# A change to a kernel

A Trainium2 kernel in Tile. Each change is traced through the code before it is run; then its result is given, and at the end why.

## The inputs

From the reference program:

~~~python
D_MODEL = 1024
BATCH = 1
SEQ = 1024
DEPTH = 1
N_MIXERS = 2
EPS = 1e-6
N_MEM = 256
MEM_HEADS = 4
MEM_HEAD_DIM = 64
MEM_WIDTH = MEM_HEADS * MEM_HEAD_DIM
MIX_WIDTH = D_MODEL - MEM_WIDTH
ML_HEADS = 4
ML_V_DIM = MIX_WIDTH // ML_HEADS
ML_QK_DIM = ML_V_DIM // 2
ML_CONV = 4
ML_CHUNK = 128
ML_IN_WIDTH = 2 * ML_HEADS * ML_QK_DIM + 2 * MIX_WIDTH + 2 * ML_HEADS + MEM_WIDTH
MLA_HEADS = 12
MLA_NOPE = 64
MLA_ROPE = 32
MLA_V = MIX_WIDTH // MLA_HEADS
MLA_Q_RANK = 384
MLA_KV_RANK = 256
MLA_IN_WIDTH = MLA_Q_RANK + MLA_KV_RANK + MLA_ROPE + MEM_WIDTH
ROPE_THETA = 10000.0
Q_BLOCK = 128
D_FF = 4 * D_MODEL
kernel_name = 'hybrid_mlstm_mla_memory_trunk'
F32 = jnp.float32
_drawn_inputs = setup_inputs
def setup_inputs(seed: int = 0) -> dict:
    key = jax.random.key(seed)
    ks = jax.random.split(key, 32)
    def dense(k, fi, fo):
        return jax.random.normal(k, (fi, fo), F32) * (fi ** -0.5)
    def gain(k, *shape):
        return 1.0 + 0.02 * jax.random.normal(k, shape, F32)
    x = jax.random.normal(ks[0], (BATCH, SEQ, D_MODEL), F32)
    mem = jax.random.normal(ks[1], (BATCH, N_MEM, D_MODEL), F32)
    positions = (jax.random.randint(ks[2], (BATCH, 1), 0, 1024, dtype=jnp.int32)
                 + jnp.arange(SEQ, dtype=jnp.int32)[None, :])
    return {
        'x': x,
        'mem': mem,
        'positions': positions,
        'mem_norm': gain(ks[3], D_MODEL),
        'w_mem_kv': dense(ks[4], D_MODEL, 2 * MEM_WIDTH),
        'norm_mix0': gain(ks[5], D_MODEL),
        'w_in0': dense(ks[6], D_MODEL, ML_IN_WIDTH),
        'b_igate0': 0.1 * jax.random.normal(ks[7], (ML_HEADS,), F32),
        'b_fgate0': jnp.linspace(3.0, 6.0, ML_HEADS, dtype=F32) + 0.1 * jax.random.normal(ks[8], (ML_HEADS,), F32),
        'w_conv0': jax.random.normal(ks[9], (ML_CONV, 2 * ML_HEADS * ML_QK_DIM), F32) * (ML_CONV ** -0.5),
        'w_hnorm0': gain(ks[10], ML_HEADS, ML_V_DIM),
        'w_out0': dense(ks[11], D_MODEL, D_MODEL),
        'norm_ffn0': gain(ks[12], D_MODEL),
        'w_ff1_0': dense(ks[13], D_MODEL, D_FF),
        'w_ff2_0': dense(ks[14], D_FF, D_MODEL),
        'norm_mix1': gain(ks[15], D_MODEL),
        'w_in1': dense(ks[16], D_MODEL, MLA_IN_WIDTH),
        'w_qnorm1': gain(ks[17], MLA_Q_RANK),
        'w_uq1': dense(ks[18], MLA_Q_RANK, MLA_HEADS * (MLA_NOPE + MLA_ROPE)),
        'w_kvnorm1': gain(ks[19], MLA_KV_RANK),
        'w_ukv1': dense(ks[20], MLA_KV_RANK, MLA_HEADS * (MLA_NOPE + MLA_V)),
        'w_out1': dense(ks[21], D_MODEL, D_MODEL),
        'norm_ffn1': gain(ks[22], D_MODEL),
        'w_ff1_1': dense(ks[23], D_MODEL, D_FF),
        'w_ff2_1': dense(ks[24], D_FF, D_MODEL),
        'final_norm': gain(ks[25], D_MODEL),
    }
def setup_inputs(seed=0):
    import zlib
    import numpy as np
    out = dict(_drawn_inputs(seed))
    spreads = {}
    factors = {'mem_norm': 8.0,
     'norm_mix0': 3.179,
     'b_igate0': 64.0,
     'w_hnorm0': 64.284,
     'norm_ffn0': 11.645,
     'final_norm': 22.371}
    for name, (base, spread) in spreads.items():
        noise = np.random.default_rng([zlib.crc32(name.encode()), seed]).standard_normal(out[name].shape)
        drawn = base * np.exp(spread * noise) if base else spread * noise
        out[name] = __import__('jax').numpy.asarray(drawn.astype(out[name].dtype))
    for name, factor in factors.items():
        out[name] = (out[name] * factor).astype(out[name].dtype)
    return out
~~~

## The kernel

This version passes the check below. Parts that the changes do not touch are left out, as marked.

~~~python
from contextlib import ExitStack
import concourse.bass as bass
import concourse.tile as tile
from concourse import mybir
from concourse.masks import make_identity
from concourse._compat import with_exitstack
F32 = mybir.dt.float32
F32R = mybir.dt.float32r
AF = mybir.ActivationFunctionType
ALU = mybir.AluOpType
AX = mybir.AxisListType
P = 128
D = 1024
KB = D // P
S = 1024
HT = 512
TPH = HT // P
NMEM = 256
H = 4
DK = 96
DV = 192
VA = DV + 2
VCOL = 2 * DV + 4
DFF = 4096
NPAIR = DFF // (2 * P)
NCH = NPAIR // 2
EPS = 1e-6
SQK = 0.25 * DK ** -0.5
SMEM = 64 ** -0.5
@with_exitstack
def trunk_kernel(ctx, tc, a, out):
    nc = tc.nc
    V, A, G, T = nc.vector, nc.scalar, nc.gpsimd, nc.tensor
    const = ctx.enter_context(tc.tile_pool(name="const", bufs=1))
    wpool = ctx.enter_context(tc.tile_pool(name="w", bufs=1))
    qkx = ctx.enter_context(tc.tile_pool(name="qkx", bufs=2))
    cm = ctx.enter_context(tc.tile_pool(name="cm", bufs=2))
    psum = ctx.enter_context(tc.tile_pool(name="ps", bufs=8, space=bass.MemoryType.PSUM))
    dram = ctx.enter_context(tc.tile_pool(name="dr", bufs=2, space=bass.MemoryType.DRAM))
    def ps(name):
        return psum.tile([P, 512], F32, tag="ps", name=name)
    small = const.tile([P, 4 * KB + 32], F32, name="small")
    nc.scalar.dma_start(small[:, :4 * KB + 24], a["cols"])
    ones = const.tile([P, P], F32, name="ones")
    V.memset(ones, 1.0)
    spare = const.tile([P, 1], F32, name="spare")
# ... lines 47 to 50 left out
    ident = const.tile([P, P], F32, name="ident")
    make_identity(nc, ident)
    tri = const.tile([P, P], F32, name="tri")
    G.affine_select(tri, ones, pattern=[[1, P]], compare_op=ALU.is_ge, fill=0.0,
                    base=0, channel_multiplier=-1)
    last = cm.tile([P, P], F32, name="last", bufs=1)
    G.affine_select(last, ones, pattern=[[0, P]], compare_op=ALU.is_ge, fill=0.0,
                    base=-(P - 1), channel_multiplier=1)
    ones_r = cm.tile([P, P], F32R, name="ones_r", bufs=1)
    V.tensor_copy(ones_r, ones)
    mhalf = const.tile([P, 16], F32, name="mhalf")
    V.memset(mhalf, -0.5)
    g_mix, g_mem, g_ffn, g_fin = (small[:, i * KB:(i + 1) * KB] for i in range(4))
    taps = small[:, 4 * KB:4 * KB + 24].rearrange("p (b j) -> p b j", j=4)
    gbias = const.tile([P, 2 * H], F32, name="gbias")
    xa = const.tile([P, 2, KB, HT], F32R, name="xa")
    queue = []
    def first_part_of(dst, src):
        if queue:
            with tc.issue_after(queue.pop()):
                i = A.activation(dst, src, AF.Copy)
            queue.append(i.ins)
        else:
            A.activation(dst, src, AF.Copy)
    def load_w(src, n, name, pool=None, engine=G):
        raw = wpool.tile([P, 512], F32, tag="raw", name=f"r_{name}", bufs=4)
        nc.sync.dma_start(raw[:, :n], src)
        if pool:
            w = pool.tile([P, 2, 2, 512], F32R, tag="hb", name=f"w_{name}", bufs=10)
            w = w[:, :, 0]
        else:
            w = wpool.tile([P, 2, 512], F32R, tag="w", name=f"w_{name}", bufs=5)
        first_part_of(w[:, 0, :n], raw[:, :n])
        i = engine.tensor_tensor(w[:, 1, :n], raw[:, :n], w[:, 0, :n], ALU.subtract)
        if engine is V:
            tc.keep_in_program_order(i)
        return w
    def mm3(out, lh, ll, rh, rl, start, stop, goes_on=False, keep=lambda i: None):
        keep(T.matmul(out, lhsT=lh, rhs=rh, start=start, stop=False, skip_group_check=goes_on))
        keep(T.matmul(out, lhsT=lh, rhs=rl, start=False, stop=False, skip_group_check=goes_on))
        keep(T.matmul(out, lhsT=ll, rhs=rh, start=False, stop=stop, skip_group_check=goes_on))
    def split(hi, lo, src):
        A.activation(hi, src, AF.Copy)
        V.tensor_tensor(lo, src, hi, ALU.subtract)
    def split_scaled(hi, lo, src, col):
        A.activation(hi, src, AF.Copy, scale=col)
        V.scalar_tensor_tensor(lo, src, col, hi, ALU.mult, ALU.subtract)
    def add_square(acc, src, first, nm):
        n = src.shape[-1]
        if first:
            A.activation(acc[:, :n], src, AF.Square)
        else:
            sq = cm.tile([P, HT], F32, tag="tmp", name=f"sq_{nm}")
            A.activation(sq[:, :n], src, AF.Square)
            V.tensor_tensor(acc[:, :n], acc[:, :n], sq[:, :n], ALU.add)
    def rms(acc, n, nm, parts=None):
        nb = n // 32
        p = ps(f"ssq_{nm}")
        if parts:
            split(*parts, acc[:, :n])
            for i in range(2):
                T.matmul(p[:, :n], lhsT=ones_r, rhs=parts[i], start=i == 0, stop=i == 1)
        else:
            T.matmul(p[:, :n], lhsT=ones, rhs=acc[:, :n], start=True, stop=True)
        t = cm.tile([P, HT], F32, tag="tmp", name=f"rt_{nm}")
        V.transpose(t[:, :n], p[:, :n])
        c = cm.tile([P, 2, 16], F32, tag="rms_c", name=f"rc_{nm}")
        tv = t[:, :n].rearrange("p (b i) -> p b i", i=32)
        V.tensor_scalar(c[:, 0, :nb], tv[:, :, 0], 1.0 / D, EPS, ALU.mult, ALU.add)
        G.tensor_tensor(c[:, 1, :nb], c[:, 0, :nb], mhalf[:, :nb], ALU.pow)
        r = cm.tile([P, HT], F32, tag="rms_r", name=f"rr_{nm}")
        V.transpose(r[:, :n], c[:, 1, :nb].unsqueeze(2).broadcast_to([P, nb, 32]))
        return r, c[:, 1, :]
    def fast_rms(sums, n, nm):
        nb = n // 32
        p = ps(f"ssq_{nm}")
        for i, (o, s) in enumerate(sums):
            st["sum_end"] = T.matmul(p[:, :n], lhsT=o, rhs=s, start=i == 0, stop=i == len(sums) - 1).ins
        t = cm.tile([P, HT], F32, tag="tmp", name=f"rt_{nm}")
        V.transpose(t[:, :n], p[:, :n])
        c = cm.tile([P, 88], F32, tag="rms_o", name=f"rc_{nm}")[:, :48].rearrange("p (i b) -> p i b", i=3)
        z, y, u = (c[:, i, :nb] for i in range(3))
        V.tensor_scalar(z, t[:, :n].rearrange("p (b i) -> p b i", i=32)[:, :, 0], 1.0 / D, EPS, ALU.mult, ALU.add)
        A.activation(y, z, AF.Ln)
        st["exp"] = A.activation(y, y, AF.Exp, scale=-0.5).ins
# ... lines 136 to 138 left out
        r = cm.tile([P, HT], F32, tag="rms_r", name=f"rr_{nm}")
        V.transpose(r[:, :n], y.unsqueeze(2).broadcast_to([P, nb, 32]))
        return r
    def rms_cols(c, n, nm):
        nt = n // P
        r = cm.tile([P, TPH], F32, tag="rms_k", name=f"rk_{nm}")
        cv = c[:, :4 * nt].rearrange("p (t q) -> p t q", q=4)
        for q in range(4):
            V.tensor_copy(r[32 * q:32 * q + 32, :nt], cv[32 * q:32 * q + 32, :, q])
        return r
    x1d = dram.tile([2, P, KB, HT], F32, tag="x1d", name="x1d", bufs=1)
    hd = dram.tile([NPAIR, P, 7, HT], F32, tag="hd", name="hd", bufs=1)
    later = []
    def wait(n):
        for _ in range(n):
            yield
    def run(dense, side=(), every=1, finish=True):
        side = iter(side)
        for i, _ in enumerate(dense):
            if i % every == every - 1:
                next(side, None)
            if later:
                later.pop(0)()
        if finish:
            for _ in side:
                pass
    def seq(*gens):
        for g in gens:
            yield from g
    att = ExitStack()
    mem = att.enter_context(tc.tile_pool(name="mem", bufs=1))
    at = att.enter_context(tc.tile_pool(name="at", bufs=1))
    kbd = mem.tile([P, 2, 2, 2 * NMEM], F32R, name="kbd")
    vmem = mem.tile([P, 2, 2, 2, 3, 64], F32R, name="vmem")
    halo = at.tile([P, 6, 3], F32, name="halo")
    whn = at.tile([P, H * DV], F32, name="whn")
    st = {}
    def load_x(h, k):
        raw = wpool.tile([P, HT], F32, tag="xr", name=f"x{h}{k}", bufs=2)
        nc.sync.dma_start(raw, a["xT"][h, :, k])
        if h == 0 and k < 2:
            col = g_mix[:, k:k + 1]
            V.tensor_scalar(xa[:, 0, k], raw, col, None, ALU.mult)
            V.scalar_tensor_tensor(xa[:, 1, k], raw, col, xa[:, 0, k], ALU.mult, ALU.subtract)
        else:
            split_scaled(xa[:, 0, k], xa[:, 1, k], raw, g_mix[:, k:k + 1])
        return raw
    def conv(h, b, qk):
        d = b + b // 3
        raw = qk[:, d]
        acc = at.tile([P, HT], F32, tag="cacc", name=f"ca{h}{b}", bufs=2)
        A.activation(acc, raw, AF.Copy, scale=taps[:, b, 3:4])
        for j in (2, 1, 0):
            n = 3 - j
            V.scalar_tensor_tensor(acc[:, n:], raw[:, :HT - n], taps[:, b, j:j + 1], acc[:, n:], ALU.mult, ALU.add)
            if h > 0:
                V.scalar_tensor_tensor(acc[:, :n], halo[:, b, j:], taps[:, b, j:j + 1], acc[:, :n],
                                       ALU.mult, ALU.add)
        if h == 0:
            V.tensor_copy(halo[:, b], raw[:, HT - 3:])
        th = cm.tile([P, HT], F32, tag="tmp", name=f"ct{h}{b}")
        A.activation(th, acc, AF.Tanh, scale=0.5)
        V.scalar_tensor_tensor(raw, th, 1.0, acc, ALU.add, ALU.mult)
        i = b % 3
        nc.sync.dma_start(qk[32 * i:32 * i + 32, 3 + 4 * (b // 3)], qk[DK:P, d])
    def project_qk(h):
        qk = qkx.tile([P, 8, HT], F32, tag="qk", name=f"qk{h}")
        st["qk", h] = qk
        acc = cm.tile([P, HT], F32, tag="acc", name=f"acc{h}")
        for gs in ([(0, 1)] if h == 0 else [(0,), (1,)]):
            p = {b: ps(f"qk{h}{b}") for g in gs for b in range(3 * g, 3 * g + 3)}
            for k in range(KB):
                if gs[0] == 0 and k == 0:
                    nxt = load_x(h, 0)
                for g in gs:
                    w = load_w(a["w_qk"][g, k], 3 * P, f"qk{h}{g}{k}")
                    if g == 0:
                        cur = nxt
                        if k < KB - 1:
                            nxt = load_x(h, k + 1)
                        if k < KB - 1:
                            add_square(acc, cur, k == 0, f"x{h}{k}")
                        if k == KB - 2:
                            add_square(acc, nxt, False, f"x{h}{k + 1}")
                    for b in range(3):
                        c = slice(b * P, (b + 1) * P)
                        mm3(p[3 * g + b], w[:, 0, c], w[:, 1, c], xa[:, 0, k], xa[:, 1, k], k == 0, k == KB - 1)
                if gs[0] == 0 and k == KB - 2:
                    st["rbc", h], c = rms(acc, HT, f"x{h}")
                    st["rk", h] = rms_cols(c, HT, f"x{h}")
                yield
            for b in p:
                V.tensor_tensor(qk[:, b + b // 3], p[b], st["rbc", h], ALU.mult)
            later.extend([lambda b=b: conv(h, b, qk) for b in p])
    def project_v(h):
        gi = at.tile([P, H, TPH], F32, tag="gi", name=f"gi{h}")
        gf = at.tile([P, H, TPH], F32, tag="gf", name=f"gf{h}")
        vs = []
        for t in range(TPH):
            v = at.tile([P, H, VA], F32, tag="v", name=f"v{h}{t}", bufs=4)
            G.memset(v[:, :, DV:DV + 1], 1.0)
            vs.append(v)
        st["v", h], st["gi", h], st["gf", h] = vs, gi, gf
        for half in range(2):
            pv = [ps(f"v{h}{half}{t}") for t in range(TPH)]
            for k in range(KB):
                w = load_w(a["w_v"][half, k], VCOL, f"v{h}{half}{k}")
                for t in range(TPH):
                    c = slice(t * P, (t + 1) * P)
                    mm3(pv[t][:, :VCOL], xa[:, 0, k, c], xa[:, 1, k, c], w[:, 0, :VCOL], w[:, 1, :VCOL],
                        k == 0, k == KB - 1)
                if k < KB - 1:
                    yield
            for t in range(TPH):
                r = st["rk", h][:, t:t + 1]
                A.activation(vs[t][:, 2 * half:2 * half + 2, :DV],
                             pv[t][:, :2 * DV].rearrange("p (h d) -> p h d", d=DV), AF.Copy, scale=r)
                g = gf if half else gi
                V.scalar_tensor_tensor(g[:, :, t], pv[t][:, 2 * DV:VCOL], r, gbias[:, half * H:half * H + H],
                                       ALU.mult, ALU.add)
            yield
    def project_o(h, nxt=None):
        gs = [at.tile([P, H, DV], F32, tag="g", name=f"g{h}{t}", bufs=4) for t in range(TPH)]
        st["g", h] = gs
        after = []
        hr = at.tile([P, TPH], F32, tag="hr", name=f"hr{h}", bufs=2)
        V.tensor_scalar(hr, st["rk", h], 0.5, None, ALU.mult)
        for half in range(2):
            po = [ps(f"o{h}{half}{t}") for t in range(TPH)]
            for k in range(KB):
                w = load_w(a["w_o"][half, k], 2 * DV, f"o{h}{half}{k}")
                for t in range(TPH):
                    c = slice(t * P, (t + 1) * P)
                    mm3(po[t][:, :2 * DV], xa[:, 0, k, c], xa[:, 1, k, c], w[:, 0, :2 * DV], w[:, 1, :2 * DV],
                        k == 0, k == KB - 1)
                if half and nxt:
                    after.append(lambda k=k: nxt(k))
                    if k >= 3:
                        after.pop(0)()
                if k < KB - 1:
                    yield
            for t in range(TPH):
                gv = gs[t][:, 2 * half:2 * half + 2].rearrange("p h d -> p (h d)")
                A.activation(gv, po[t][:, :2 * DV], AF.Tanh, scale=hr[:, t:t + 1])
                V.scalar_tensor_tensor(gv, gv, 1.0, whn[:, 2 * half * DV:(2 * half + 2) * DV], ALU.add, ALU.mult)
            if half:
                for f in after:
                    f()
            yield
    def project_qmem(h):
        qm = mem.tile([P, 2, 2, HT], F32R, tag="qm", name=f"qm{h}")
        st["qm", h] = qm
        for b in range(2):
            p = ps(f"qm{h}{b}")
            for u in range(2):
                w = load_w(a["w_qm"][b, u], 512, f"qm{h}{b}{u}")
                for kk in range(4):
                    k = 4 * u + kk
                    c = slice(kk * P, (kk + 1) * P)
                    mm3(p, w[:, 0, c], w[:, 1, c], xa[:, 0, k], xa[:, 1, k], k == 0, k == KB - 1)
                if u == 0:
                    yield
            t = at.tile([P, HT], F32, tag="cacc", name=f"qmt{h}{b}", bufs=2)
            V.tensor_tensor(t, p, st["rbc", h], ALU.mult)
            split(qm[:, b, 0], qm[:, b, 1], t)
            yield
    def memory_load():
        xm = qkx.tile([P, KB, 2, NMEM], F32R, tag="qk", name="xm")
        acc = cm.tile([P, HT], F32, tag="acc", name="accm")
        for k in range(KB):
            raw = wpool.tile([P, HT], F32, tag="xr", name=f"xm{k}", bufs=2)
            nc.sync.dma_start(raw[:, :NMEM], a["memT"][:, k])
            split_scaled(xm[:, k, 0], xm[:, k, 1], raw[:, :NMEM], g_mem[:, k:k + 1])
            add_square(acc, raw[:, :NMEM], k == 0, f"m{k}")
            yield
        st["xm"] = xm, acc
    def memory_kv():
        xm, acc = st["xm"]
        zero = at.tile([P, HT], F32, tag="cacc", name="zero", bufs=2)
        V.memset(zero, 0.0)
        pk = []
        for b in range(2):
            p = ps(f"mk{b}")
            pk.append(p)
            for u in range(2):
                w = load_w(a["w_mk"][b, u], 512, f"mk{b}{u}")
                for kk in range(4):
                    k = 4 * u + kk
                    cc = slice(kk * P, (kk + 1) * P)
                    mm3(p[:, :NMEM], w[:, 0, cc], w[:, 1, cc], xm[:, k, 0], xm[:, k, 1], k == 0, k == KB - 1)
                if (b, u) == (1, 0):
                    rbc, c = rms(acc, NMEM, "m", [kbd[:, 1, i, :NMEM] for i in range(2)])
                    rk = rms_cols(c, NMEM, "m")
                yield
        for b, p in enumerate(pk):
            t = at.tile([P, HT], F32, tag="cacc", name=f"mkt{b}", bufs=2)
            V.tensor_tensor(t[:, :NMEM], p[:, :NMEM], rbc[:, :NMEM], ALU.mult)
            for e in range(2):
                rows = slice(64 * e, 64 * e + 64)
                own = slice(NMEM * e, NMEM * e + NMEM)
                oth = slice(NMEM * (1 - e), NMEM * (1 - e) + NMEM)
                A.activation(kbd[rows, b, :, oth], zero[rows].rearrange("p (i m) -> p i m", i=2), AF.Copy)
                A.activation(kbd[rows, b, 0, own], t[rows, :NMEM], AF.Copy)
                V.tensor_tensor(kbd[rows, b, 1, own], t[rows, :NMEM], kbd[rows, b, 0, own], ALU.subtract)
        for t in range(2):
            for j in range(2):
                A.activation(vmem[:, t, j, :, 1], zero[:, :2 * 64].rearrange("p (b d) -> p b d", b=2), AF.Copy)
        pv = [ps(f"mv{t}") for t in range(2)]
        for u in range(4):
            w = load_w(a["w_mv"][u], 512, f"mv{u}")
            for kk in range(2):
                k = 2 * u + kk
                cc = slice(kk * NMEM, (kk + 1) * NMEM)
                for t in range(2):
                    c = slice(t * P, (t + 1) * P)
                    mm3(pv[t][:, :NMEM], xm[:, k, 0, c], xm[:, k, 1, c], w[:, 0, cc], w[:, 1, cc],
                        k == 0, k == KB - 1)
            if u < 3:
                yield
        for t in range(2):
            s = at.tile([P, HT], F32, tag="cacc", name=f"mvt{t}", bufs=2)
            V.tensor_scalar(s[:, :NMEM], pv[t][:, :NMEM], rk[:, t:t + 1], None, ALU.mult)
            s = s[:, :NMEM].rearrange("p (b e d) -> p b e d", b=2, e=2)
            for b in range(2):
                split(vmem[:, t, 0, b, 0::2], vmem[:, t, 1, b, 0::2], s[:, b])
        yield
    def gates(h):
        n = H * TPH
        fl = lambda t: t.rearrange("p h c -> p (h c)")
        nt = lambda nm, bufs=1: at.tile([P, n], F32, tag=nm, name=f"{nm}{h}", bufs=bufs)
        f, ii = fl(st["gf", h]), fl(st["gi", h])
        e, u, l, a_c = nt("ge"), nt("gu"), nt("gl"), nt("ga", 2)
        bp, end = (at.tile([P, 2 * n], F32, tag=nm, name=f"{nm}{h}") for nm in ("gbp", "gend"))
        b_s, pnat, bend, pmax = bp[:, :n], bp[:, n:], end[:, :n], end[:, n:]
        V.scalar_tensor_tensor(e, f, -1.0, f, ALU.mult, ALU.max)
        A.activation(e, e, AF.Exp, scale=-1.0)
        V.tensor_scalar(u, e, 1.0, None, ALU.add)
        A.activation(l, u, AF.Ln)
        V.scalar_tensor_tensor(u, u, -1.0, e, ALU.add, ALU.subtract)
        V.tensor_tensor(l, l, u, ALU.subtract)
        V.scalar_tensor_tensor(l, f, 0.0, l, ALU.min, ALU.subtract)
        yield from wait(3)
        p = ps(f"gb{h}")
        T.matmul(p[:, 0:n], lhsT=tri, rhs=l, start=True, stop=True)
        V.tensor_copy(b_s, p[:, 0:n])
        V.tensor_tensor(a_c, ii, b_s, ALU.subtract)
        yield from wait(2)
        pt = ps(f"ga{h}")
        T.transpose(pt[:n, :P], in_=a_c, identity=ident)
        aT = cm.tile([P, HT], F32, tag="tmp", name=f"gaT{h}")[:n, :2 * P].rearrange("p (i j) -> p i j", i=2)
        V.tensor_copy(aT[:, 0], pt[:n, :P])
        V.tensor_tensor_scan(aT[:, 1], aT[:, 0], aT[:, 0], -3.0e38, ALU.max, ALU.max)
        pd = dram.tile([n, P], F32, tag="pd", name=f"pd{h}")
        nc.sync.dma_start(pd, aT[:, 1])
        yield
        pn = ps(f"gp{h}")
        T.transpose(pn[:, :n], in_=aT[:, 1], identity=ident[:n, :n])
        V.tensor_copy(pnat, pn[:, :n])
        yield
        T.matmul(pn[:, n:3 * n], lhsT=last, rhs=bp, start=True, stop=True)
        V.tensor_copy(end, pn[:, n:3 * n])
        mp = at.tile([P, H, TPH + 1], F32, tag="mprev", name=f"mp{h}", bufs=2)
        if h == 0:
            V.memset(mp[:, :, 0], 0.0)
        else:
            V.tensor_copy(mp[:, :, 0], st["mp"][:, :, TPH])
        for i in range(H):
            V.tensor_tensor_scan(mp[:, i, 1:], pmax[:, i * TPH:(i + 1) * TPH], bend[:, i * TPH:(i + 1) * TPH],
                                 mp[:, i, 0:1], ALU.max, ALU.add)
        st["mp"] = mp
        v3 = lambda t: t.rearrange("p (h c) -> p h c", c=TPH)
        m0 = mp[:, :, :TPH]
        uu, dec, emn, mend = nt("guu", 2), nt("gdec", 2), nt("gemn", 2), nt("gme")
        V.tensor_tensor(v3(mend), m0, v3(pmax), ALU.max)
        V.tensor_tensor(uu, a_c, mend, ALU.subtract)
        A.activation(uu, uu, AF.Exp)
        V.tensor_tensor(v3(dec), m0, v3(mend), ALU.subtract)
        A.activation(dec, dec, AF.Exp)
        V.tensor_tensor(v3(emn), m0, v3(pnat), ALU.max)
        V.tensor_tensor(emn, emn, b_s, ALU.add)
        A.activation(emn, emn, AF.Exp, scale=-1.0)
        st["gt", h] = dict(a=v3(a_c), mp=mp, u=v3(uu), dec=v3(dec), emn=v3(emn), pd=pd)
        yield
    def mlstm_chunk(h, t):
        c = h * TPH + t
        tok = slice(t * P, (t + 1) * P)
        nm = f"{c}"
        qk, v, gt = st["qk", h], st["v", h][t], st["gt", h]
        m = at.tile([P, H, P], F32, tag="m", name=f"m{nm}", bufs=2)
        src = gt["pd"].rearrange("(h c) j -> c h j", c=TPH)[t]
        nc.sync.dma_start(m, src.unsqueeze(0).broadcast_to([P, H, P]))
        V.tensor_tensor(m, m, gt["mp"][:, :, t].unsqueeze(2).broadcast_to([P, H, P]), ALU.max)
        w = at.tile([P, H, P], F32, tag="wt", name=f"wt{nm}", bufs=2)
# ... lines 432 to 445 left out
        if c < 2 * TPH - 1:
# ... lines 447 to 449 left out
            uk = at.tile([P, H, DK], F32, tag="uk", name=f"uk{nm}", bufs=2)
# ... lines 451 to 453 left out
        C = st.get("C")
        pn = [ps(f"n{nm}{j}") for j in range(2)]
        for i in range(H):
            o = pn[i // 2][:, (i % 2) * VA:(i % 2) * VA + DV + 1]
            T.matmul(o, lhsT=w[:, i], rhs=v[:, i, :DV + 1], start=True, stop=c == 0)
            if c > 0:
                T.matmul(o, lhsT=qa[:DK, i], rhs=C[:, i, :DV + 1], start=False, stop=True)
        if c < 2 * TPH - 1:
            pc = [ps(f"c{nm}{j}") for j in range(2)]
            C2 = at.tile([DK, H, VA], F32, tag="C", name=f"C{nm}", bufs=2)
# ... lines 464 to 473 left out
        y, g = at.tile([P, H * DV], F32, tag="y", name=f"y{nm}", bufs=4), st["g", h][t]
        st["y", h, t] = y
        sc = at.tile([P, 5, H], F32, tag="sc", name=f"sc{nm}", bufs=2)
# ... lines 477 to 493 left out
    def scores(h, t):
        c, tok, qm = h * TPH + t, slice(t * P, (t + 1) * P), st["qm", h]
        cst = at.tile([P, 3, H], F32, tag="cst", name=f"cst{c}", bufs=2)
        nmax, sm, rs = (cst[:, i] for i in range(3))
        prs = []
        for b in range(2):
            own = slice(2 * b, 2 * b + 2)
            p = ps(f"cs{c}{b}")
            mm3(p, qm[:, b, 0, tok], qm[:, b, 1, tok], kbd[:, b, 0], kbd[:, b, 1], True, True)
            pv = p.rearrange("p (e m) -> p e m", e=2)
            V.tensor_reduce(nmax[:, own], pv, AX.X, ALU.max)
            V.tensor_scalar(nmax[:, own], nmax[:, own], -SMEM, None, ALU.mult)
            pr = at.tile([P, 2, NMEM], F32, tag="pr", name=f"pr{c}{b}", bufs=2)
            for e in range(2):
                i = 2 * b + e
                A.activation(pr[:, e], pv[:, e], AF.Exp, bias=nmax[:, i:i + 1], scale=SMEM,
                             accum_out=sm[:, i:i + 1])
            V.reciprocal(rs[:, own], sm[:, own])
            for e in range(2):
                V.tensor_scalar(pr[:, e], pr[:, e], rs[:, 2 * b + e:2 * b + e + 1], None, ALU.mult)
            prs.append(pr)
        return prs
    def transposes(h, t, prs, pT):
        for b in range(2):
            pt = ps(f"ct{h * TPH + t}{b}")
            for e in range(2):
                for mb in range(2):
                    j = 2 * e + mb
                    T.transpose(pt[:, j * P:(j + 1) * P], in_=prs[b][:, e, mb * P:(mb + 1) * P], identity=ident)
            tok = slice(t % 2 * P, t % 2 * P + P)
            split(pT[:, 4 * b:4 * b + 4, 0, tok], pT[:, 4 * b:4 * b + 4, 1, tok],
                  pt.rearrange("p (j t) -> p j t", t=P))
    def values(h, t, pT):
        po = ps(f"co{h * TPH + t}")
        for b in range(2):
            o = po[:, b * 2 * P:(b + 1) * 2 * P]
            for e in range(2):
                for mb in range(2):
                    v = [vmem[:, mb, i, b].rearrange("p a d -> p (a d)")[:, 64 * e:64 * e + P] for i in range(2)]
                    j = 4 * b + 2 * e + mb
                    mm3(o, v[0], v[1], pT[:, j, 0], pT[:, j, 1], j % 4 == 0, j % 4 == 3)
        tok = slice((t - 1) * P, (t + 1) * P)
        V.tensor_copy(st["ym", h][:, :, tok], po.rearrange("p (b t) -> p b t", b=2))
    def tiles(h):
        st["ym", h] = at.tile([P, 2, HT], F32, tag="ym", name=f"ym{h}", bufs=2)
        pT = qkx.tile([P, 2 * H, 2, 2 * P], F32R, tag="qk", name=f"pT{h}")
        prs = scores(h, 0)
        yield from wait(3 - h)
        for t in range(TPH):
            transposes(h, t, prs, pT)
            if t < TPH - 1:
                prs = scores(h, t + 1)
            yield from wait(2)
            if t % 2:
                yield from wait(1)
                values(h, t, pT)
    def transpose_y(h, k):
        if k < 6:
            p = ps(f"yt{h}{k}")
            for t in range(TPH):
                T.transpose(p[:, t * P:(t + 1) * P], in_=st["y", h, t][:, k * P:(k + 1) * P], identity=ident)
        else:
            p = st["ym", h][:, k - 6]
        split(xa[:, 0, k], xa[:, 1, k], p)
    def project_out(h, nxt=None):
        acc = cm.tile([P, HT], F32, tag="acc", name=f"facc{h}")
        st["facc", h] = acc
        for b in range(KB):
            res = wpool.tile([P, HT], F32, tag="xr", name=f"res{h}{b}", bufs=2)
            nc.sync.dma_start(res, a["xT"][h, :, b])
            p = ps(f"wo{h}{b}")
            for u in range(2):
                w = load_w(a["w_out"][b, u], 512, f"wo{h}{b}{u}")
                for kk in range(4):
                    k = 4 * u + kk
                    c = slice(kk * P, (kk + 1) * P)
                    mm3(p, w[:, 0, c], w[:, 1, c], xa[:, 0, k], xa[:, 1, k], k == 0, k == KB - 1)
                if b == KB - 1 and nxt:
                    for k in range(4 * u, 4 * u + 4):
                        nxt(k)
                if u == 0:
                    yield
            if b == 0:
                x1 = st["x1", h] = qkx.tile([P, KB, HT], F32, tag="qk", name=f"x1{h}")
            V.tensor_tensor(x1[:, b], p, res, ALU.add)
            if h and b == KB - 1:
                sq = st["last_sq"] = cm.tile([P, HT], F32, tag="tmp", name="sq_last")
                st["squared"] = A.activation(sq, x1[:, b], AF.Square).ins
            else:
                add_square(acc, x1[:, b], b == 0, f"f{h}{b}")
            if b % 2:
                nc.sync.dma_start(x1d[h, :, b - 1:b + 1], x1[:, b - 1:b + 1])
            yield
    chunks = lambda h: seq(*(mlstm_chunk(h, t) for t in range(TPH)))
    run(project_qk(0))
    nc.sync.dma_start(gbias, a["gbias"].partition_broadcast(P))
    nc.sync.dma_start(whn, a["whn"].partition_broadcast(P))
    run(project_v(0), memory_load())
    run(seq(memory_kv(), project_qmem(0)), seq(wait(4), gates(0)))
    run(project_o(0), tiles(0))
    run(seq(project_qk(1), project_v(1)), chunks(0), every=2)
    rest = seq(gates(1), tiles(1), chunks(1))
    run(seq(project_qmem(1), project_o(1, lambda k: transpose_y(0, k))), rest, finish=False)
    run(project_out(0, lambda k: transpose_y(1, k)), rest)
    att.close()
    fp = ctx.enter_context(tc.tile_pool(name="ff", bufs=1))
    def right_tile(nm):
        return fp.tile([P, 2, 2, HT], F32R, tag="hb", name=nm, bufs=10)
    B11, B21, B22, T1, T2 = ([right_tile(f"{nm}_{k}") for k in range(2)] for nm in ("B11", "B21", "B22", "T1", "T2"))
    T3, T4 = ([xa[:, :, k:k + 2] for k in (b, b + 2)] for b in (0, 4))
    gain = lambda b: g_ffn[:, b:b + 1]
    ORDER = ("1", "2", "6", "5", "7", "4", "3")
    BEGUN = 6
    def w_parts(pool, srcs, nm, homes=None, on=None, both=None, on_v="36"):
        raw = {}
        def load(key):
            tag, bufs = ("xr", 2) if key == "22" else ("raw", 4)
            r = wpool.tile([P, 512], F32, tag=tag, name=f"r_{nm}{key}", bufs=bufs)
            nc.sync.dma_start(r, srcs[key])
            raw[key] = r
        if both is not None:
            r = pool.tile([P, 2, 512], F32, tag="hraw", name=f"r_{nm}", bufs=2)
            nc.sync.dma_start(r, both.rearrange("i p c -> p i c"))
            raw["11"], raw["21"] = r[:, 0], r[:, 1]
        for key in srcs:
# ... lines 619 to 622 left out
            elif key in homes:
                raw[key] = homes[key]
                nc.sync.dma_start(raw[key], srcs[key])
        sums, made = {}, {}
        def comb(key, x, y, op):
            t = pool.tile([P, 512], F32, tag="sum", name=f"{key}_{nm}", bufs=3)
            i = (on or G).tensor_tensor(t, x, y, op)
            if on:
                tc.keep_in_program_order(i)
            sums[key] = t
            return t
        def add_up():
            comb("S1", raw["21"], raw["22"], ALU.add)
            comb("S2", sums["S1"], raw["11"], ALU.subtract)
# ... lines 637 to 639 left out
        def get(i):
            if i not in made:
                made[i] = make(i, on or lows)
            return made[i]
        lows = None
        def again(*keys):
            nonlocal lows
            lows = V
            for key in keys:
                load(key)
        get.again = again
        def make(i, lows):
# ... lines 652 to 667 left out
            w = wpool.tile([P, 2, 512], F32R, tag="w", name=f"w{i}_{nm}", bufs=5)
# ... lines 669 to 675 left out
    def pair_parts(p, homes=None, on=None):
        return w_parts(fp, {f"{i + 1}{j + 1}": a["w_ff1"][2 * p + i, j] for i in range(2) for j in range(2)},
                       f"a{p}", homes, on, a["w_ff1"][2 * p:2 * p + 2, 0] if p > 1 else None,
                       "3645" if p < BEGUN else "36")
    x0, dense = st["x1", 0], project_out(1)
    hraw = [fp.tile([P, 2, HT], F32, tag="hraw", name=f"hs_{i}", bufs=2) for i in range(2)]
    for i, _ in enumerate(dense):
        if i == 4:
            r = rms(st["facc", 0], HT, "f0", [T2[0][:, i, 0] for i in range(2)])[0]
            tc.keep_in_program_order(A.preload_act_table_set("natural_log_exp_and_others"))
        if i >= 6 and i < 14:
            b = i - 6
            V.scalar_tensor_tensor(x0[:, b], x0[:, b], gain(b), r, ALU.mult, ALU.mult)
            t = (B11 if b < 4 else B21)[b % 4 // 2][:, :, b % 2]
            split(t[:, 0], t[:, 1], x0[:, b])
        if i == 8:
            a0 = pair_parts(0, {"21": hraw[1][:, 0], "22": hraw[1][:, 1], "11": hraw[0][:, 1]})
            a0.again()
    x1_ = st["x1", 1]
    def other_half():
        r = fast_rms([(ones, st["facc", 1]), (ones, st["last_sq"])], HT, "f1")
        keep = tc.keep_in_program_order
        def high(dst, b, src):
            A.activation(dst[b // 2][:, 0, b % 2], src, AF.Copy)
        def low(dst, b, src):
            keep(V.tensor_tensor(dst[b // 2][:, 1, b % 2], src, dst[b // 2][:, 0, b % 2], ALU.subtract))
        def norm(k):
            keep(V.scalar_tensor_tensor(x1_[:, k], x1_[:, k], gain(k), r, ALU.mult, ALU.mult))
        def t1(b):
            keep(V.tensor_tensor(x0[:, b], x1_[:, b], x0[:, b], ALU.subtract))
            high(T1, b, x0[:, b])
# ... lines 707 to 751 left out
    SLOT = {i: n for n, i in enumerate(ORDER)}
    def product1(bank, w, i, start):
        r = right[i]
        for k in range(4):
            c = slice(k * P, (k + 1) * P)
            mm3(bank, w[:, 0, c], w[:, 1, c], r[k // 2][:, 0, k % 2], r[k // 2][:, 1, k % 2],
                start and k == 0, k == 3, not start, tc.keep_in_program_order)
    def relu_square(dst, src):
        A.activation(dst, src, AF.Relu)
        A.activation(dst, dst, AF.Square)
    class Pair:
        pass
    def early():
        pairs = [Pair() for _ in range(BEGUN)]
        units, steps = {}, None
        def unit(u):
            if u < 2 * BEGUN:
                units[u] = load_w(a["w_ff1"][u // 2 * 2, u % 2], 512, f"e{u}", engine=G if u < 5 else V)
            elif u - 2 * BEGUN < 3:
                a0("657"[u - 2 * BEGUN])
        def sum_up(o):
            tc.keep_in_program_order(V.tensor_tensor(o.s0, o.s0, o.Y, ALU.add))
# ... lines 774 to 778 left out
        for j in range(2 * BEGUN):
            o = pairs[j // 2]
            if j % 2 == 0:
                o.p, o.X = j // 2, ps(f"fX{j // 2}")
                product1(o.X, units.pop(j), "1", True)
                if o.p:
                    tag = ("acc", "acc", "tmp", "tmp", "rms_r")[o.p - 1]
                    o.s0 = cm.tile([P, HT], F32, tag=tag, name=f"hs{o.p}")
                else:
                    o.s0 = hraw[0][:, 0]
                A.activation(o.s0, o.X, AF.Copy)
            else:
                o.Y = ps(f"fY{o.p}")
                if j == 1:
                    steps = other_half()
                    next(steps)
                    with tc.issue_after(st["sum_end"]):
                        product1(o.Y, units.pop(j), "2", True)
# ... lines 797 to 805 left out
            if j >= 2:
                for _ in range(n):
                    next(steps, None)
        return pairs, steps, sum_up
    def first_part(p):
# ... lines 811 to 815 left out
        if p > 1:
            o.h = qkx.tile([P, 7, HT], F32, tag="qk", name=f"hq{p}")
            o.s = [o.h[:, SLOT[i]] for i in "173"]
        elif p:
            o.s = [None, hraw[1][:, 1], cm.tile([P, HT], F32, tag="rms_r", name="hs_1")]
# ... lines 821 to 824 left out
        else:
            A.activation(o.s[0], o.X, AF.Copy)
        return o
    def second_part(o):
        if o.p not in begun:
            o.Y = ps(f"fY{o.p}")
            product1(o.Y, o.w("2"), "2", True)
            V.tensor_tensor(o.s[0], o.s[0], o.Y, ALU.add)
            relu_square(o.s[0], o.s[0])
    def third_part(o):
        product1(o.X, o.w("6"), "6", False)
        A.activation(o.s[1], o.X, AF.Copy)
    def product5(o):
        o.Z = ps(f"fZ{o.p}")
        product1(o.Z, o.w("5"), "5", True)
    def product7(o):
        product1(o.X, o.w("7"), "7", False)
        A.activation(o.s[2], o.X, AF.Copy)
    def sixth_part(o):
        if o.p < 2:
            o.h = qkx.tile([P, 7, HT], F32, tag="qk", name=f"hq{o.p}")
        else:
            product7(o)
        h22 = o.h[:, SLOT["3"]]
        V.tensor_tensor(h22, o.s[2], o.Z, ALU.add)
        if o.p in begun:
            relu_square(o.h[:, SLOT["1"]], o.s[0])
        relu_square(h22, h22)
    def fourth_part(o):
        product1(o.X, o.w("4"), "4", False)
        h21 = o.h[:, SLOT["2"]]
        relu_square(h21, o.X)
    def fifth_part(o):
        product1(o.Z, o.w("3"), "3", False)
        h12 = o.h[:, SLOT["7"]]
        V.tensor_tensor(h12, o.s[1], o.Z, ALU.add)
        relu_square(h12, h12)
        if o.p < NPAIR - 2:
# ... lines 863 to 866 left out
            V.tensor_tensor(t4, h21, t2, ALU.subtract)
            nc.sync.dma_start(hd[o.p], o.h)
        else:
            for n in (0, 1, 4, 6):
                nc.sync.dma_start(hd[o.p, :, n], o.h[:, n])
    begun, steps, sum_up = early()
    begun, old = {o.p: o for o in begun}, None
    def go_on(n):
        for _ in range(n):
            next(steps, None)
    for p in range(NPAIR):
        cur = first_part(p)
# ... lines 879 to 913 left out
    def load_x1(h):
        x1.append(qkx.tile([P, KB, HT], F32, tag="qk", name=f"xo{h}"))
        for b in range(0, KB, 4):
            nc.sync.dma_start(x1[h][:, b:b + 2], x1d[h, :, b:b + 2])
        for b in range(2, KB, 4):
            nc.sync.dma_start(x1[h][:, b:b + 2], x1d[h, :, b:b + 2])
    def right_parts(c, n):
        raw = fp.tile([P, 2, HT], F32, tag="hraw", name=f"hr{c}{n}", bufs=2)
        nc.sync.dma_start(raw, hd[2 * c:2 * c + 2, :, n].rearrange("q p t -> p q t"))
        t = right_tile(f"hb{c}{n}")
        split(t[:, 0], t[:, 1], raw)
        return t
    def product2(banks, w, r, start):
        for e in range(2):
            for k in range(2):
                c = slice((2 * e + k) * P, (2 * e + k + 1) * P)
                mm3(banks[e], w[:, 0, c], w[:, 1, c], r[:, 0, k], r[:, 1, k], start and k == 0, k == 1, not start)
    def add_out(i, h, o, banks):
        for e in range(2):
            x = x1[h][:, 4 * i + o.ob + e]
            V.tensor_tensor(x, x, banks[e], ALU.add)
    def two(nm, o):
        return [ps(f"{nm}{o.c}{o.ob}{e}") for e in range(2)]
    def quarter_first(c, q, rights):
        o = Pair()
        o.c, o.ob, o.r = c, 2 * q, rights
        o.w = w_parts(fp, {f"{i + 1}{j + 1}": a["w_ff2"][c, q, i, j] for i in range(2) for j in range(2)}, f"b{c}{q}")
        o.X = two("gX", o)
        if "1" not in rights:
            rights["1"] = right_parts(c, SLOT["1"])
        product2(o.X, o.w("1"), rights["1"], True)
        add_out(0, 0, o, o.X)
        return o
    def step(o, i):
# ... lines 948 to 953 left out
        elif i == "6":
            product2(o.X, o.w(i), o.r[i], False)
            add_out(0, 1, o, o.X)
        elif i == "5":
# ... lines 958 to 960 left out
        elif i == "7":
            product2(o.X, o.w(i), o.r[i], False)
            add_out(1, 1, o, o.X)
        elif i == "4":
            product2(o.X, o.w(i), o.r[i], False)
            add_out(1, 0, o, o.X)
        else:
            product2(o.Z, o.w(i), o.r[i], False)
            add_out(0, 1, o, o.Z)
    last_pair, old = old, None
# ... lines 971 to 993 left out
    def last_chunk():
# ... lines 995 to 997 left out
        ws, waiting, outs, late = {}, None, [], []
        for h, t0, n in ((0, 0, HT), (1, 0, HT // 2), (1, HT // 2, HT // 2)):
            tok = slice(t0, t0 + n)
            acc = cm.tile([P, HT], F32, tag="acc", name=f"oacc{h}{t0}")
            for b in range(KB):
# ... lines 1003 to 1008 left out
                for j in range(2):
                    w = ws[b - e, j]
                    for k in range(2):
                        cc = slice((2 * e + k) * P, (2 * e + k + 1) * P)
                        mm3(p[:, :n], w[:, 0, cc], w[:, 1, cc], hs[j, h][:, 0, k, tok], hs[j, h][:, 1, k, tok],
                            j == 0 and k == 0, j == 1 and k == 1)
                x = x1[h][:, b, tok]
                V.tensor_tensor(x, x, p[:, :n], ALU.add)
                if b < KB - 2 or t0 == 0:
                    add_square(acc, x, b == 0, f"o{h}{t0}{b}")
                else:
                    sq = fp.tile([P, HT], F32, tag="sum", name=f"sq_o{h}{t0}{b}", bufs=3)
                    A.activation(sq[:, :n], x, AF.Square)
                    late.append(sq)
                if waiting and b == 3:
                    outs.append(finish(*waiting))
            while outs:
                outs.pop()()
            if not late:
                late = fp.tile([P, 2, 2, HT], F32R, tag="hb", name=f"sum_o{h}{t0}", bufs=10)[:, 0]
                split(late[:, 0, :n], late[:, 1, :n], acc[:, :n])
                late = [(ones_r, late[:, i, :n]) for i in range(2)]
            else:
                late = [(ones, s[:, :n]) for s in [acc, *late]]
            waiting, late = (h, t0, n, late), []
        finish(*waiting)()
    def finish(h, t0, n, sums):
        tok = slice(t0, t0 + n)
        r = fast_rms(sums, n, f"o{h}{t0}")
        on_pool = {(0, 0): range(KB), (1, 0): (0, 1, 3, 4, 5, 7), (1, HT // 2): (3, 7)}[h, t0]
        def write():
            for b in range(KB):
                o = x1[h][:, b, tok]
                A.activation(o, o, AF.Copy, scale=g_fin[:, b:b + 1])
                (G if b in on_pool else V).tensor_tensor(o, o, r[:, :n], ALU.mult)
                if b % 2:
                    nc.sync.dma_start(out[h, :, b - 1:b + 1, tok], x1[h][:, b - 1:b + 1, tok])
        return write
    last_chunk()
def _lay_out(i):
    import numpy as np
    c = np.ascontiguousarray
    def halves(xT, n):
        return c(xT.reshape(KB, P, -1, n).transpose(2, 1, 0, 3))
    def blocks(w):
        n = w.shape[1] // P
        return c(w.reshape(2, 4, P, n, P).transpose(3, 0, 2, 1, 4).reshape(n, 2, P, 512))
    def cols(v):
        return v.reshape(KB, P).T
# ... lines 1058 to 1060 left out
    for s in range(2):
        for b in range(3):
            base = s * H * DK
            order += list(range(base + b * DK, base + (b + 1) * DK))
            order += list(range(base + 3 * DK + 32 * b, base + 3 * DK + 32 * b + 32))
    o0 = qk_w + H * DV
    g0 = o0 + H * DV
# ... lines 1068 to 1070 left out
    conv = i["w_conv0"][:, order].reshape(4, 6, P).transpose(2, 1, 0).reshape(P, 24)
    wmv = i["w_mem_kv"][:, NMEM:]
    return {
        "xT": halves(i["x"][0].T, HT),
        "memT": c(i["mem"][0].T.reshape(KB, P, NMEM).transpose(1, 0, 2)),
        "cols": c(np.concatenate([cols(i["norm_mix0"]), cols(i["mem_norm"]), cols(i["norm_ffn0"]),
                                  cols(i["final_norm"]), conv], axis=1)),
# ... lines 1078 to 1082 left out
        "w_qm": blocks(wqm),
        "w_mk": blocks(i["w_mem_kv"][:, :NMEM]),
        "w_mv": c(wmv.reshape(4, 2, P, NMEM).transpose(0, 2, 1, 3).reshape(4, P, 512)),
        "w_out": blocks(i["w_out0"]),
        "w_ff1": blocks(i["w_ff1_0"]),
# ... lines 1088 to 1090 left out
def kernel(**inputs):
    import numpy as np
    import concourse.bacc as bacc
    from concourse.bass_utils import run_bass_kernel_spmd
    need = ["x", "mem", "mem_norm", "w_mem_kv", "norm_mix0", "w_in0", "b_igate0", "b_fgate0", "w_conv0",
            "w_hnorm0", "w_out0", "norm_ffn0", "w_ff1_0", "w_ff2_0", "final_norm"]
    arrays = _lay_out({k: np.asarray(inputs[k]) for k in need})
    nc = bacc.Bacc("TRN2", target_bir_lowering=False, num_devices=1)
    aps = {k: nc.dram_tensor(k, v.shape, mybir.dt.from_np(v.dtype), kind="ExternalInput").ap()
           for k, v in arrays.items()}
    out = nc.dram_tensor("out", (2, P, KB, HT), F32, kind="ExternalOutput").ap()
# ... lines 1102 to 1107 left out
~~~

## The check

Each version is built for the chip and then run in the instruction-level simulator with its race detector on. The run must end, and the outputs must be finite and agree with the reference within bounds. A version can fail by a data race, a semaphore race, a deadlock, NaN or inf, wrong values, a read of memory that it has not written, or a refusal by the build. The simulator fills memory that was never written with NaN and refuses most reads of bytes that still belong to an earlier tile. Tile gives a tile its slot at its first write; tiles of one tag take their slots in the order in which the code first writes them, while other ready work may be reordered; a deadlock over slots is found when the kernel is built.

## Change 1, to the kernel above

~~~diff
--- before.py
+++ after.py
@@ -107,9 +107,10 @@
         nb = n // 32
         p = ps(f"ssq_{nm}")
         if parts:
-            split(*parts, acc[:, :n])
-            for i in range(2):
-                T.matmul(p[:, :n], lhsT=ones_r, rhs=parts[i], start=i == 0, stop=i == 1)
+            split(*parts, acc)
+            terms = [x[:, c:c + n] for x in parts for c in range(0, HT, n)]
+            for i, x in enumerate(terms):
+                T.matmul(p[:, :n], lhsT=ones_r, rhs=x, start=i == 0, stop=i == len(terms) - 1)
         else:
             T.matmul(p[:, :n], lhsT=ones, rhs=acc[:, :n], start=True, stop=True)
         t = cm.tile([P, HT], F32, tag="tmp", name=f"rt_{nm}")
@@ -165,6 +166,16 @@
     def seq(*gens):
         for g in gens:
             yield from g
+    def turns(*gens):
+        gens = [iter(g) for g in gens]
+        while gens:
+            for g in list(gens):
+                try:
+                    next(g)
+                except StopIteration:
+                    gens.remove(g)
+                else:
+                    yield
     att = ExitStack()
     mem = att.enter_context(tc.tile_pool(name="mem", bufs=1))
     at = att.enter_context(tc.tile_pool(name="at", bufs=1))
@@ -302,20 +313,32 @@
             V.tensor_tensor(t, p, st["rbc", h], ALU.mult)
             split(qm[:, b, 0], qm[:, b, 1], t)
             yield
+    def memory_zeros():
+        zero = at.tile([P, HT], F32, tag="cacc", name="zero", bufs=2)
+        V.memset(zero, 0.0)
+        for b in range(2):
+            for e in range(2):
+                rows = slice(64 * e, 64 * e + 64)
+                oth = slice(NMEM * (1 - e), NMEM * (1 - e) + NMEM)
+                A.activation(kbd[rows, b, :, oth], zero[rows].rearrange("p (i m) -> p i m", i=2), AF.Copy)
+        for t in range(2):
+            for j in range(2):
+                A.activation(vmem[:, t, j, :, 1], zero[:, :2 * 64].rearrange("p (b d) -> p b d", b=2), AF.Copy)
     def memory_load():
         xm = qkx.tile([P, KB, 2, NMEM], F32R, tag="qk", name="xm")
         acc = cm.tile([P, HT], F32, tag="acc", name="accm")
-        for k in range(KB):
+        for k in range(0, KB, 2):
             raw = wpool.tile([P, HT], F32, tag="xr", name=f"xm{k}", bufs=2)
-            nc.sync.dma_start(raw[:, :NMEM], a["memT"][:, k])
-            split_scaled(xm[:, k, 0], xm[:, k, 1], raw[:, :NMEM], g_mem[:, k:k + 1])
-            add_square(acc, raw[:, :NMEM], k == 0, f"m{k}")
+            nc.sync.dma_start(raw.rearrange("p (k m) -> p k m", m=NMEM), a["memT"][:, k:k + 2])
+            for i in range(2):
+                split_scaled(xm[:, k + i, 0], xm[:, k + i, 1], raw[:, i * NMEM:(i + 1) * NMEM],
+                             g_mem[:, k + i:k + i + 1])
+            yield
+            add_square(acc, raw, k == 0, f"m{k}")
             yield
         st["xm"] = xm, acc
     def memory_kv():
         xm, acc = st["xm"]
-        zero = at.tile([P, HT], F32, tag="cacc", name="zero", bufs=2)
-        V.memset(zero, 0.0)
         pk = []
         for b in range(2):
             p = ps(f"mk{b}")
@@ -327,7 +350,8 @@
                     cc = slice(kk * P, (kk + 1) * P)
                     mm3(p[:, :NMEM], w[:, 0, cc], w[:, 1, cc], xm[:, k, 0], xm[:, k, 1], k == 0, k == KB - 1)
                 if (b, u) == (1, 0):
-                    rbc, c = rms(acc, NMEM, "m", [kbd[:, 1, i, :NMEM] for i in range(2)])
+                    parts = wpool.tile([P, 2, 512], F32R, tag="w", name="sums_m", bufs=5)
+                    rbc, c = rms(acc, NMEM, "m", [parts[:, i] for i in range(2)])
                     rk = rms_cols(c, NMEM, "m")
                 yield
         for b, p in enumerate(pk):
@@ -336,13 +360,8 @@
             for e in range(2):
                 rows = slice(64 * e, 64 * e + 64)
                 own = slice(NMEM * e, NMEM * e + NMEM)
-                oth = slice(NMEM * (1 - e), NMEM * (1 - e) + NMEM)
-                A.activation(kbd[rows, b, :, oth], zero[rows].rearrange("p (i m) -> p i m", i=2), AF.Copy)
                 A.activation(kbd[rows, b, 0, own], t[rows, :NMEM], AF.Copy)
                 V.tensor_tensor(kbd[rows, b, 1, own], t[rows, :NMEM], kbd[rows, b, 0, own], ALU.subtract)
-        for t in range(2):
-            for j in range(2):
-                A.activation(vmem[:, t, j, :, 1], zero[:, :2 * 64].rearrange("p (b d) -> p b d", b=2), AF.Copy)
         pv = [ps(f"mv{t}") for t in range(2)]
         for u in range(4):
             w = load_w(a["w_mv"][u], 512, f"mv{u}")
@@ -543,7 +562,7 @@
             transposes(h, t, prs, pT)
             if t < TPH - 1:
                 prs = scores(h, t + 1)
-            yield from wait(2)
+            yield from wait(3 - h)
             if t % 2:
                 yield from wait(1)
                 values(h, t, pT)
@@ -585,13 +604,14 @@
                 nc.sync.dma_start(x1d[h, :, b - 1:b + 1], x1[:, b - 1:b + 1])
             yield
     chunks = lambda h: seq(*(mlstm_chunk(h, t) for t in range(TPH)))
+    memory_zeros()
     run(project_qk(0))
     nc.sync.dma_start(gbias, a["gbias"].partition_broadcast(P))
     nc.sync.dma_start(whn, a["whn"].partition_broadcast(P))
     run(project_v(0), memory_load())
-    run(seq(memory_kv(), project_qmem(0)), seq(wait(4), gates(0)))
-    run(project_o(0), tiles(0))
-    run(seq(project_qk(1), project_v(1)), chunks(0), every=2)
+    rest = seq(wait(1), gates(0), wait(4), tiles(0), chunks(0))
+    run(seq(project_qmem(0), turns(memory_kv(), project_o(0))), rest, finish=False)
+    run(seq(project_qk(1), project_v(1)), rest, every=2)
     rest = seq(gates(1), tiles(1), chunks(1))
     run(seq(project_qmem(1), project_o(1, lambda k: transpose_y(0, k))), rest, finish=False)
     run(project_out(0, lambda k: transpose_y(1, k)), rest)
~~~

### Trace

1. The hunks, in order.
 - `rms`: with `parts`, splits all of `acc` and sums slices of width n (`ssq` bank).
 - `turns`: new round-robin generator.
 - `memory_zeros`: the zero fills of `kbd` and `vmem` move to the start (tag "cacc").
 - `memory_load`: two k blocks per DMA into one "xr" tile; squares go into a 512-wide `acc`.
 - `memory_kv`: `parts` now come from tag "w"; its zero fills are gone.
 - `tiles`: `wait(2)` becomes `wait(3 - h)`.
 - Driver: one side generator `rest` runs beside `project_qmem(0)` and `turns(memory_kv(), project_o(0))`, then beside `project_qk(1)`, `project_v(1)`.

2. Do the sums still match? `memory_load` runs k = 0, 2, 4, 6. The DMA destination is [128, 2, 256], the source `a["memT"][:, k:k + 2]` is [128, 2, 256]. `add_square(acc, raw, k == 0, ...)` has n = 512, so columns 0–255 hold even blocks and 256–511 odd ones; k = 0 writes all 512. In `rms` with n = 256, `range(0, 512, 256)` gives c = 0, 256, hence four matmuls, start on the first, stop on the fourth. Both halves add into one [128, 256] output. The other printed caller with `parts`, "f0", has n = 512: two terms, as before. Splits read `raw[:, i * NMEM:...]` with gain column k + i. The values agree.

3. Is `parts` legal and written? `[P, 2, 512]` F32R is the shape of every "w" tile; `parts[:, i]` is [128, 512], matching `acc`. `split` writes both before the matmuls read them, and `ones_r` is F32R too. The slot is released after four matmuls. Closed.

4. Zero fills. The fills cover rows 64e with columns `oth`, both planes, both b; `memory_kv` fills `own`. Together these are all of `kbd`. `vmem[..., 1]` is zeroed, 0::2 is written later. `kbd[:, 1, i, :NMEM]` no longer serves as scratch, so the early zeros are not overwritten: that removal is needed and present. ScalarE and VectorE writes to SBUF, legal.

5. Does a side reader come before its data in the code? Dense yields: `project_qmem` 1–4; then `memory_kv` at 5, 7, 9, 11, 13, 15, 17, 19 and `project_o` at 6, 8, ..., 20, then 21–28.
 The side: `wait(1)` is next 1; `gates` is 2–9 (3 + 2 + 1 + 1 + 1); `wait(4)` is 10–13; `scores(0, 0)` runs at next 14. `qm` is complete by dense 4, and `kbd` is written between dense 11 and 13. Good.
 `transposes` for t = 0 at 17, for t = 1 at 20, `values(1)` at 24, t = 3 transposes at 27, `values(3)` at 31. `vmem` is finished by dense 19. Good.

6. Tag "qk", two slots: qk0, xm, pT0, qk1. pT0 is first written at next 17, but the last reads of `xm`, those of u = 3, are traced between dense 18 and 19. Can pT0's wait for xm block those reads? They need a raw slot, a "w" slot and banks mv0, mv1. The banks were first written at u = 0, and, once filled, earlier "w" tiles are read only by matmuls into banks already held. None depends on pT0. Other ready work may pass the blocked `split`, so xm is released and pT0 follows. No cycle there.

7. PSUM in the same window. Near dense 9: mk0, mk1, four o banks, gp and ssq_m make eight; gb and ga were read earlier. At next 14: mv 2, o 4, cs 2 make eight. At 17: mv 2, o 4, ct 2 make eight, and cs10 waits. mv frees after u = 3 through "cacc" tiles with no dependence on ct; o frees after k = 7. The later four o banks come after cs and ct of t = 1 in tag order, and none of the holders waits on them. Closed.

8. The next run, `every=2`. Nexts 29, 30, 31 fall at dense yields 2, 4, 6. qk1 is first written after yield 8, hence after `values(3)` at yield 6; pT0's slot can free for qk1. qk0 stays for the chunks. Closed.

9. The chunks start two nexts later than before. v1's four tiles reuse the slots of v0, which chunks still read, while `project_v(1)` holds four banks per half. Could half 0's banks wait for v0 while half 1 takes the rest, leaving chunks no bank? By dense yield 24 the chunks have had ten nexts instead of twelve. At three yields per chunk only chunk 3 remains: held 1 + 4. At four, chunks 2 and 3 remain: held 2 + 4, leaving two banks for `pn`. Chunk yield points are in left-out lines of `mlstm_chunk`, so the exact count cannot be formed. The printed lines show no closed cycle; this stays the main residual risk.

10. Smaller rings. "rms_r" and "rms_k" (two each): x0, m, x1; x1 is first written at k = 6 of the next run, after the m reads and the `hr` read at the start of `project_o(0)`. `qm1` (one slot) is written only after `rest` has been drained by the finishing run. `xa` is rewritten in `project_qk(1)` after `project_o(0)`'s reads, which Tile orders.

11. Weighing. Values, coverage and read-before-write close on printed lines. The riskiest new access is pT0's first write while `xm` has reads still to be traced; it closes because those reads need only banks and weights that do not wait on pT0. What remains is the slot wait between v1 and the later chunks, possible but not shown. The forecast is a pass, with deadlock as the alternative.

Verdict before the run: it passes the check (chance of passing: 76 in 100).

### Result

The version passed the check. It also gave the right result on a Trainium2 chip.

## Why change 1 passed

A near version deadlocked:

~~~text
DeadlockException: Deadlock detected!
Tile v10_2175 (needed by I-2176, InstMemset from kernel.py::250) is waiting for a slot of tag 'v' of pool 'at' (bufs=4); all of that tag's slots are held by v00_434, v01_436, v02_438, v03_440.
Tile x12_1663 (needed by I-1664, InstDMACopy from kernel.py::189) is waiting for a slot of tag 'xr' of pool 'w' (bufs=2); all of that tag's slots are held by x10_1635, x11_1644.
Tile qm_m_1037 (needed by I-1039, InstActivation from kernel.py::93) is waiting for a slot of tag 'qm' of pool 'mem' (bufs=1); all of that tag's slots are held by qm0_834.
[cut]
~~~

From that version to this one:

~~~diff
--- before.py
+++ after.py
@@ -351,6 +351,6 @@
                     mm3(p[:, :NMEM], w[:, 0, cc], w[:, 1, cc], xm[:, k, 0], xm[:, k, 1], k == 0, k == KB - 1)
                 if (b, u) == (1, 0):
-                    qm = mem.tile([P, 2, 2, HT], F32R, tag="qm", name="qm_m")
-                    rbc, c = rms(acc, NMEM, "m", [qm[:, 0, i] for i in range(2)])
+                    parts = wpool.tile([P, 2, 512], F32R, tag="w", name="sums_m", bufs=5)
+                    rbc, c = rms(acc, NMEM, "m", [parts[:, i] for i in range(2)])
                     rk = rms_cols(c, NMEM, "m")
                 yield
~~~

The break point is where the memory RMS keeps its split sums. Change 1 runs `project_qmem(0)` before `memory_kv()`, so `qm0` is written first, and it keeps the single slot of tag "qm" until `scores(0, t)` has read it for every t. Those scores also read `kbd`, whose own columns come from `t`, the product of `p` and `rbc`. `rbc` comes from the `rms(acc, NMEM, "m", ...)` that needs the split.

The near version put the split in `qm_m`, tag "qm". Its message says so: `qm_m_1037`, needed by an InstActivation, waits while `qm0_834` holds the only slot. That closes a cycle: qm_m, rbc, kbd, scores, qm0's release. The waits of `v10` and `x12` are likely downstream; the message is cut.

The passing line is `parts = wpool.tile([P, 2, 512], F32R, tag="w", name="sums_m", bufs=5)`. The earlier holders of that ring are weight tiles read by matmuls that do not need `rbc`, so a slot frees. The rule, from the message and code: a tile cannot be written while its slot's holder still has a reader that depends on that tile. Before the change the split used `kbd` itself, and `memory_kv()` ran ahead of `project_qmem(0)`. The chip run was also right.

The trace in hindsight. The yield counts recount: 4, then 8 of `memory_kv` alternating with 8 of `project_o`, then 8 more, 28 in all; `scores(0, 0)` at next 14, `values(3)` at next 31. Step 6 comes nearest: of the weights for the later u = 3 reads it notes that "earlier "w" tiles are read only by matmuls into banks already held", and the same holds of the tiles ahead of `sums_m` in that ring, which is why it gets a slot. Step 3 checked that tile's shape and release but not its wait, and of the single "qm" slot that `qm0` holds, step 10 asked only about `qm1`. Step 9 rested on the left-out yields of `mlstm_chunk`; the pass settles that doubt about v1 and the chunks for this order.

To carry over. When producers are reordered and a scratch tile moves to another tag, list the tiles already holding that tag and check that none of their remaining readers depends on what the scratch tile produces.
